# Fused retention, latent attention, hybrid mixer and MLP blocks over 256 tokens

A Trainium2 kernel in raw Bass, and a series of changes to it. Each change is traced through the code, then its result is given.

The kernel streams weight blocks from HBM through a six-slot `raw` buffer, splits each into a high and a low part in the four-slot rings `whi` and `wlo`, and multiplies with three matmuls per product. `stream_plan` fixes the order of the weight blocks and of the `ada` blocks, which the vector engine sums into accumulators that `ada_done` turns into modulation and gate values. Small jobs wait in the queue `side`, and `gemm` runs them between its blocks through `step_jobs()`. Most activations live in one `arena` whose columns are laid out anew for each stage. Each engine has a `Line` that records instructions with the semaphore counts they wait for; on a line with `steps`, a call without `free=True` also waits for everything recorded earlier on that line.

## The inputs

The reference program's inputs, by name, type and shape:

~~~text
x: float32 [1, 256, 2048]
c: float32 [1, 2048]
positions: int32 [1, 256]
ada_w: float32 [2, 2048, 6144]
ada_b: float32 [2, 6144]
norm_g: float32 [2, 2048]
ret_w_in: float32 [1, 2048, 12288]
ret_gn_g: float32 [1, 4096]
ret_w_out: float32 [1, 4096, 2048]
mla_w_in: float32 [1, 2048, 3136]
mla_q_norm_g: float32 [1, 512]
mla_w_uq: float32 [1, 512, 3072]
mla_kv_norm_g: float32 [1, 512]
mla_w_ukv: float32 [1, 512, 4096]
mla_w_out: float32 [1, 2048, 2048]
final_norm_g: float32 [2048]
attn_norm_2: float32 [1, 2048]
w_in_2: float32 [1, 2048, 5632]
sgu_w_2: float32 [1, 8, 128, 128]
sgu_b_2: float32 [1, 8, 128]
conv_w_2: float32 [1, 3, 768]
q_norm_2: float32 [1, 64]
k_norm_2: float32 [1, 64]
w_out_2: float32 [1, 2048, 2048]
mlp_norm_2: float32 [1, 2048]
w_mlp_in_2: float32 [1, 2048, 8192]
w_mlp_out_2: float32 [1, 8192, 2048]
~~~

## The kernel

This version passes the check below. Parts that the changes do not touch are left out, as marked.

~~~python
from collections import deque
from contextlib import ExitStack
import numpy as np
import concourse.bass as bass
from concourse import mybir
F32 = mybir.dt.float32
F32R = mybir.dt.float32r
I32 = mybir.dt.int32
ALU = mybir.AluOpType
ACT = mybir.ActivationFunctionType
AX_X = mybir.AxisListType.X
P = 128
D = 2048
EPS = 1e-6
RAW = 6
RING = 4
POOLED = 256
TAIL = 1
AHEAD = 20
PHASES = [range(4 * i, 4 * i + 4) for i in range(4)]
NEG = -1e30
PI = float(np.pi)
PI_IN = 3.1415925
MAGIC = 12582912.0
C1 = 6.28125
C2 = float(np.float32(2.0 * np.pi - C1))
C2 = float((np.array([C2], np.float32).view(np.uint32) & np.uint32(0xFFFFF000)).view(np.float32)[0])
C3 = float(np.float32(2.0 * np.pi - C1 - C2))
COLS = {}
# ... lines 30 to 34 left out
NCOL = _at
K_ID, K_MLA, K_FREQ, K_D, K_B2 = 0, 128, 384, 544, 544 + 2048
NCONST = K_B2 + 3 * 384
class Count:
    def __init__(self, handle, step=1):
        self.handle, self.step, self.n = handle, step, 0
class Line:
    def __init__(self, count, steps=False):
        self.count, self.items, self.steps = count, [], steps
    def __call__(self, fn, *waits, inc=True, count=None, free=False):
        tok = None
        if self.steps and not free and self.count.n:
            waits += ((self.count, self.count.n),)
        c = (count or self.count) if inc else None
        if c is not None:
            c.n += c.step
            tok = (c, c.n)
        self.items.append((fn, [w for w in waits if w is not None], c))
        return tok
    def play(self, eng):
        seen = {}
        for fn, waits, c in self.items:
            for s, v in waits:
                if seen.get(s, 0) < v:
                    eng.wait_ge(s.handle, v)
                    seen[s] = v
            ins = fn(eng)
            if c is not None:
                ins.then_inc(c.handle, c.step)
def stream_plan():
    w = [("w", "ret_in", g * 16 + kb, 1024) for kbs in PHASES for g in range(5) for kb in kbs]
    first = len(w)
    for p in range(1, 4):
        w += [("w", "ret_in", p * 48 + i, 1024) for i in range(32 if p == 1 else 0, 48)]
        if p >= 2:
            w += [("w", "ret_out", (p - 2) * 32 + i, 1024) for i in range(32)]
    n0 = len(w)
    w += [("w", "mla_in", i, 1024) for i in range(16)]
    w += [("w", "mla_kr", 0, 1024)]
    w += [("w", "mla_in", 16 + i, 1024) for i in range(16)]
    def half(h):
        return ([("w", "uq_n", h * 4 + i, 1024) for i in range(4)] + [("w", "uq_r", h * 4 + i, 512) for i in range(4)]
                + [("w", "ukv_k", h * 4 + i, 1024) for i in range(4)] + [("w", "ukv_v", h * 4 + i, 1024) for i in range(4)])
    w += half(0)
    w += [("w", "mla_in", 32 + i, 1024) for i in range(16)]
    w += half(1)
    w += [("w", "mla_out", i, 1024) for i in range(32)]
    w += [("w", "in2", i, 1024) for i in range(48)]
# ... lines 83 to 86 left out
    two = [("w", "mlp2", i, 1024) for i in range(128)]
    w += one[0:16]
    for g in range(1, 8):
        w += one[g * 16:g * 16 + 16] + two[(g - 1) * 16:g * 16]
    w += two[112:128]
    ada = [("ada", 0, g, k) for g in range(4) for k in range(16)]
    plan, ada = ada[:AHEAD], ada[AHEAD:]
    for i in range(first):
        plan.append(w[i])
        while ada and 64 - len(ada) < AHEAD + (i + 1) * 4 / 5:
            plan.append(ada.pop(0))
    ada = [("ada", 0, g, k) for g in (4, 5) for k in range(16)]
    ada += [("ada", 1, g, k) for g in range(4) for k in range(16)]
    gate = [("ada", 1, g, k) for g in (4, 5) for k in range(16)]
    total = len(ada)
    for i, item in enumerate(w[first:]):
        plan.append(item)
        while ada and total - len(ada) < (i + 1) * total // (n0 - first - 8):
            plan.append(ada.pop(0))
        if n0 - first + 3 < i and gate:
            plan.append(gate.pop(0))
    assert not ada
    return plan
def fused_blocks(nc, ins, out):
    with ExitStack() as ctx:
        def sb(name, shape, dt=F32):
            return ctx.enter_context(nc.sbuf_tensor(name, shape, dt))
        def sem(name, step=1):
            return Count(ctx.enter_context(nc.semaphore(name)), step)
        raw = sb("raw", [P, RAW, 1024])
# ... lines 117 to 131 left out
        NA = 16860
        arena = sb("arena", [P, NA])
        ps = [ctx.enter_context(nc.psum_tensor(f"ps{i}", [P, 512], F32)) for i in range(8)]
# ... lines 135 to 155 left out
        def col(name, i=0, n=1):
            a = COLS[name][0] + i
            return cols[:, a:a + n]
        def load(i, dst, src, *waits):
            return sp(lambda e: e.dma_start(dst, src), *waits, count=s_in[i])
        free = deque((b, None) for b in range(8))
        def take():
            return free.popleft()
        def release(b, tok):
            free.append((b, tok))
# ... lines 166 to 169 left out
        ready = {}
        acc = {}
        side = deque()
        urgent = deque()
        def pump(upto, stop=None):
            while state["next"] < (stop or len(plan)) and (stop or state["w"] <= upto):
                n = state["next"]
                state["next"] += 1
                kind = plan[n][0]
                slot = n % RAW
                if kind == "w":
                    _, name, idx, ncol = plan[n]
                    r = raw[:, slot, 0:ncol]
                    t_in = sp(lambda e, r=r, s=ins[name][idx]: e.dma_start(r, s), *raw_read[slot], count=s_raw[slot])
                    i = state["w"]
                    state["w"] += 1
                    q = i % RING
                    hi, lo = whi[:, q, 0:ncol], wlo[:, q, 0:ncol]
                    t_hi = act(lambda e, hi=hi, r=r: e.activation(hi, r, ACT.Copy), t_in, ring_read[q])
                    line = pool if i < POOLED and i % 4 == 3 else dve
                    t_lo = line(lambda e, hi=hi, lo=lo, r=r: e.tensor_tensor(lo, r, hi.bitcast(F32), ALU.subtract),
                                t_hi, ring_read[q], free=True)
                    ready[i] = (q, t_hi, t_lo)
                    raw_read[slot] = (t_hi, t_lo)
                else:
                    _, layer, g, k = plan[n]
                    r = raw[:, slot, :]
                    t_in = sp(lambda e, r=r, s=ins["ada"][layer, g, k]: e.dma_start(r, s), *raw_read[slot], count=s_raw[slot])
                    raw_read[slot] = (ada_block(layer, g, k, r, t_in),)
        def ada_block(layer, g, k, r, t_in):
            while k == 0 and urgent:
                urgent.popleft()[1]()
            m = acc.get("n", 0)
            bufs = late_accs if layer and g > 3 else accs
            main, other = bufs[m % 2], bufs[(m + 1) % 2]
            second = k > 2 and k % 2 == 1
            a = other if second else main
            ck = cact[:, k:k + 1]
            if k in (0, 3):
                t = dve(lambda e: e.tensor_scalar(a, r, ck, None, ALU.mult), t_in, t_cact, acc.get(("read", k == 3)), acc.get("late"), free=True)
            else:
                t = dve(lambda e: e.scalar_tensor_tensor(out=a, in0=r, scalar=ck, in1=a, op0=ALU.mult, op1=ALU.add),
                        t_in, acc["t", second], free=True)
            acc["t", second] = t
            if k == 15:
                ts = dve(lambda e: e.tensor_tensor(main, main, other, ALU.add), t, acc["t", False])
                acc["read", False] = ts
                urgent.append((state["used"] + (1 if layer == 0 and g < 4 else 3), lambda: ada_done(layer, g, main, ts)))
                acc["n"] = m + 1
            return t
        def ada_done(layer, g, a, t):
            if g < 4:
                o = mod[:, layer, 0:2, 4 * g:4 * g + 4]
                a0 = COLS["ada_b"][0] + layer * 48
                bc = cols[:, a0:a0 + 32].rearrange("p (c j) -> p c j", c=2)[:, :, 4 * g:4 * g + 4]
            else:
                o = mod[:, layer, 2, 8 * (g - 4):8 * g - 24]
                bc = col("ada_b", layer * 48 + 32 + 8 * (g - 4), 8)
            if layer == 0 and g < 4:
                b, w = take()
                for j in range(8):
# ... lines 231 to 251 left out
            mod_tok[layer, g] = tb
        def gate_rows(layer, j, *waits):
            b, w = take()
            for i in range(4):
                gs = gsc[:, i % 2, :]
                t = dve(lambda e, gs=gs, i=i: e.tensor_scalar(gs, ones[:, :], mod[:, layer, 2, 4 * j + i:4 * j + i + 1], None, ALU.mult),
                        mod_tok[layer, 4 + j // 2], acc.get(("g", i % 2)))
                acc["g", i % 2] = tm = pe(lambda e, gs=gs, i=i: e.matmul(ps[b][:, i * P:(i + 1) * P], gs, ident[:, :], start=True, stop=True), t, w)
            gate_tok[layer] = act(lambda e: e.activation(gate[:, j * 512:j * 512 + 512], ps[b][:, :], ACT.Copy), tm, *waits)
            release(b, gate_tok[layer])
        at_tok = [[None] * 16 for _ in range(2)]
# ... lines 263 to 270 left out
        def drain():
            while urgent:
                urgent.popleft()[1]()
            while side:
                job = side.popleft()
                if job:
                    job()
        def next_block(held=0):
# ... lines 279 to 281 left out
            return ready.pop(i)
        def gemm(slot, kbs, ncol, evac, tail=TAIL):
            order = [(n, tb) for tb in range(2) for n in range(ncol // 512)]
            got = {key: take() for key in order}
            kbs = list(kbs)
            head = len(kbs) - tail
            toks = {}
            def mm(key, kb, q, m, t_w, first, last, inc):
                n, tb = key
                b, w = got[key]
                xs = (ahi, alo, ahi)[m][:, slot, kb, tb * P:(tb + 1) * P]
                ws = (whi, whi, wlo)[m][:, q, n * 512:n * 512 + 512]
                return pe(lambda e: e.matmul(ps[b][:, :], xs, ws, start=first, stop=last),
                          w if first else None, t_w, at_tok[slot][kb], inc=inc)
            for i in range(head):
                q, t_hi, t_lo = next_block()
                kb = kbs[i]
                for tb in range(2):
                    for m in range(3):
                        for key in order:
                            if key[1] == tb:
                                tok = mm(key, kb, q, m, t_lo if m == 2 else t_hi, i == 0 and m == 0, False,
                                         m == 2 and key == order[-1])
                ring_read[q] = at_read[slot][kb] = tok
                step_jobs()
            blocks = [next_block(j) for j in range(tail)]
            for c, key in enumerate(order):
                for j, (q, t_hi, t_lo) in enumerate(blocks):
                    kb = kbs[head + j]
                    for m in range(3):
                        end = j == tail - 1 and m == 2
                        tok = mm(key, kb, q, m, t_lo if m == 2 else t_hi, head + j == 0 and m == 0, end,
                                 m == 2 and (end or key == order[-1]))
                    if key == order[-1]:
                        ring_read[q] = at_read[slot][kb] = tok
                toks[key] = tok
                if 0 < c < tail:
                    step_jobs()
            evac({k: v[0] for k, v in got.items()}, toks)
            step_jobs()
        def gemm_t(slot, kbs, evac):
            got = [take() for _ in range(4)]
            last = len(kbs) - 1
            for i, kb in enumerate(kbs):
                q, t_hi, t_lo = next_block()
                xh, xl = ahi[:, slot, kb, :], alo[:, slot, kb, :]
                for m, (xs, ws) in enumerate(((xh, whi), (xl, whi), (xh, wlo))):
                    for c in range(8):
                        b, w = got[c // 2]
                        tok = pe(lambda e, b=b, xs=xs, ws=ws, c=c, m=m, i=i, q=q: e.matmul(
                            ps[b][:, (c % 2) * 256:(c % 2) * 256 + 256], ws[:, q, c * P:(c + 1) * P], xs,
                            start=(i == 0 and m == 0 and c % 2 == 0), stop=(i == last and m == 2), skip_group_check=True),
                            w if i == 0 and m == 0 else None, t_lo if m == 2 else t_hi, at_tok[slot][kb],
                            inc=(m == 2 and c == 7))
                ring_read[q] = tok
                at_read[slot][kb] = tok
                if i != last:
                    step_jobs()
            evac([b for b, _ in got], tok)
            step_jobs()
        def xpose(blocks, *waits):
            b, w = take()
            for i, s in enumerate(blocks):
                tok = pe(lambda e, i=i, s=s: e.transpose(ps[b][:, i * P:(i + 1) * P], s, ident[:, :]),
                         w, t_id, *waits, inc=(i == len(blocks) - 1))
            return b, tok
        def split_at(slot, kb0, nb, b, tok, scale=None):
# ... lines 349 to 364 left out
        def rstd_of(dst, src, n, *waits):
            w = dst.shape[-1]
            t = pool(lambda e: e.tensor_scalar(dst, src, 1.0 / n, EPS, ALU.mult, ALU.add), *waits)
            return pool(lambda e: e.tensor_tensor(dst, dst, mhalf[:, 0:w], ALU.pow), t, t_mhalf)
        def square(o, tb, c, src, junk, *waits):
            N["sq", o, tb, c] = act(lambda e: e.activation(junk, src, ACT.Square, accum_out=stat[:, o + 4 * tb + c:o + 4 * tb + c + 1]), *waits)
# ... lines 371 to 376 left out
        def norm_diag(o):
            diagonals(stat[:, o + 10:o + 12], rstd_of(stat[:, o + 10:o + 12], stat[:, o + 8:o + 10], D, mean_square(o)))
        def norm_turn(k2):
# ... lines 380 to 387 left out
            return b, tok
        def norm_at(slot, k2, layer=None, scale=None, tmp=None, turned=None):
            b, tok = turned or norm_turn(k2)
            if layer is None:
                split_at(slot, 2 * k2, 2, b, tok, lambda j: scale[:, 2 * k2 + j:2 * k2 + j + 1])
                return
            tt = tmp[:, (k2 % 2) * 512:(k2 % 2) * 512 + 512]
            for j in range(2):
                kb = 2 * k2 + j
                o, src = tt[:, j * 256:j * 256 + 256], ps[b][:, j * 256:j * 256 + 256]
                a, s = mod[:, layer, 1, kb:kb + 1], mod[:, layer, 0, kb:kb + 1]
                waits = (tok, mod_tok[layer, kb // 4], N.get(("tmp", k2 % 2)))
                if k2 % 2:
                    t0 = act(lambda e, o=o, src=src, a=a, s=s: e.activation(o, src, ACT.Identity, scale=a, bias=s), *waits)
# ... lines 402 to 404 left out
            hi, lo = (a[:, slot, 2 * k2:2 * k2 + 2, :].rearrange("p a b -> p (a b)") for a in (ahi, alo))
            t1 = act(lambda e: e.activation(hi, tt, ACT.Copy), t0, at_read[slot][2 * k2], at_read[slot][2 * k2 + 1])
            t2 = dve(lambda e: e.tensor_tensor(lo, tt, hi.bitcast(F32), ALU.subtract), t1)
            N["tmp", k2 % 2] = at_tok[slot][2 * k2] = at_tok[slot][2 * k2 + 1] = t2
        def rope(dst, src, tok, heads, half, tabs, tb, scr, war=None):
            n = heads * half
            v = src[:, 0:2 * n].rearrange("p (h c d) -> p h c d", h=heads, c=2)
            d = dst.rearrange("p (h c d) -> p h c d", h=heads, c=2)
            s = [scr[:, i * 512:i * 512 + 2 * n].rearrange("p (h c d) -> p h c d", h=heads, c=2) for i in range(2)]
            for i, (o, t) in enumerate(zip(s, tabs)):
                f = t[:, tb, :].unsqueeze(1).unsqueeze(1).to_broadcast([P, heads, 2, half])
                t_s = dve(lambda e, o=o, f=f: e.tensor_tensor(o, v, f, ALU.mult), tok, N["rope"], free=i == 1)
            dve(lambda e: e.tensor_tensor(d[:, :, 0, :], s[0][:, :, 0, :], s[1][:, :, 1, :], ALU.subtract), t_s, war)
            t = dve(lambda e: e.tensor_tensor(d[:, :, 1, :], s[0][:, :, 1, :], s[1][:, :, 0, :], ALU.add), t_s, war, free=True)
            return t_s, t
        def attend(heads, masks, scale, nm, dn, S, ET, st, scores, values):
            def stage1():
                for third in range(3):
                    b, w = take()
                    hs = heads if third == 0 else heads[2 * third - 2:2 * third]
                    nk = P if third == 0 else 256
                    qs = slice(0, P) if third == 0 else slice(P, 256)
                    for i, h in enumerate(hs):
                        ops = scores(h, qs, slice(0, nk))
                        for j, (l, r, rdy) in enumerate(ops):
                            tok = pe(lambda e, b=b, i=i, j=j, l=l, r=r, nk=nk, m=len(ops): e.matmul(
                                ps[b][:, i * nk:(i + 1) * nk], l, r, start=(j == 0), stop=(j == m - 1)),
                                w, *rdy, inc=(i == len(hs) - 1 and j == len(ops) - 1))
                    n = len(hs)
                    sv = S[:, third, :].rearrange("p (h k) -> p h k", h=n)
                    mk = masks[0 if third == 0 else 1].unsqueeze(1).to_broadcast([P, n, nk])
# ... lines 436 to 458 left out
        K = ins["consts"]
# ... lines 460 to 522 left out
        L = {}
        def qk_evac(banks, toks):
            for n in range(2):
                for tb in range(2):
                    b = banks[n, tb]
                    t_b, L["rp", n] = rope(rp[:, n, tb, :], ps[b], toks[n, tb], 2, 128, (cos128, sin128), tb, scr, L.get(("rpT", n)))
                    release(b, t_b)
        def qk_turn(n, j):
            blocks = [rp[:, n, tb, (2 * j + i) * P:(2 * j + i + 1) * P] for i in range(2) for tb in range(2)]
            b, tok = xpose(blocks, L["rp", n])
# ... lines 533 to 535 left out
            release(b, L["qkT", n, j])
        def v_evac(banks, toks):
            for tb in range(2):
                for n in range(2):
# ... lines 540 to 542 left out
                    release(b, L["v"])
        def g_evac(banks, toks):
            for tb in range(2):
                for n in range(2):
# ... lines 547 to 549 left out
                    release(b, L["sg"])
        def ret_scores(p, h):
            b, w = take()
            for lo_, n, q0 in ((0, 256, 0), (256, 128, 128)):
                for c in range(2):
                    tok = pe(lambda e, lo_=lo_, n=n, q0=q0, c=c: e.matmul(
                        ps[b][:, lo_:lo_ + n], kT[:, 2 * h + c, q0:q0 + P], qT[:, 2 * h + c, q0:q0 + n],
                        start=(c == 0), stop=(c == 1)), w, L["qkT", 0, h], L["qkT", 1, h], inc=(q0 == 128 and c == 1))
            L["scores"] = tok
            dt = dtab[:, 2 * p + h, :]
            t = dve(lambda e: e.tensor_tensor(sT[:, h, 0:256], ps[b][:, 0:256], dt, ALU.mult), tok, t_D, L.get(("sTr", h)))
            L["sT", h] = dve(lambda e: e.tensor_tensor(sT[:, h, 256:384], ps[b][:, 256:384], dt[:, 0:P], ALU.mult), tok)
            release(b, L["sT", h])
        def ret_values(p, h):
            hs = slice(h * 512, h * 512 + 512)
            for tb in range(2):
# ... lines 566 to 579 left out
                release(b, t)
                L["z", tb] = dve(lambda e, tb=tb: e.tensor_tensor(sg[:, tb, hs], yn[:, tb, :], sg[:, tb, hs], ALU.mult), t, L["sg"])
        def ret_turn(p, j):
            blocks = [sg[:, tb, (2 * j + i) * P:(2 * j + i + 1) * P] for i in range(2) for tb in range(2)]
            b, tok = xpose(blocks, L["z", 0], L["z", 1])
            L["zT"] = tok
            split_at(1, (p % 2) * 8 + 2 * j, 2, b, tok, lambda i: col("gn_g", p * 8 + 2 * j + i))
        def parts(ph, buf, name, done):
            def evac(banks, toks):
                for tb in range(2):
                    for n in range(2):
                        b, o = banks[n, tb], buf(n, tb)
                        if ph == 0:
                            t = act(lambda e, b=b, o=o: e.activation(o, ps[b][:, :], ACT.Copy), toks[n, tb])
                        else:
                            t = dve(lambda e, b=b, o=o: e.tensor_tensor(o, ps[b][:, :], o, ALU.add), toks[n, tb], L["part", name, n, tb], free=True)
                        L["part", name, n, tb] = t
                        release(b, t)
                        if ph == 3:
                            done(n, tb, o, t)
            return evac
        def qk_done(n, tb, o, t):
            L["rp", n] = rope(rp[:, n, tb, :], o, t, 2, 128, (cos128, sin128), tb, scr, L.get(("rpT", n)))[1]
        def v_done(n, tb, o, t):
            L["v"] = t
        def v_next_done(n, tb, o, t):
            L["v next"] = t
        def v_copy():
            for tb in range(2):
                L["v"] = L["v copied"] = act(lambda e, tb=tb: e.activation(v[:, tb, :], v_next[:, tb, :], ACT.Copy), L["v next"], L["pv"])
        def g_done(n, tb, o, t):
            L["sg"] = act(lambda e: e.activation(o, o, ACT.Silu), t)
        def qk_part(n, tb):
            return (qT, kT)[n].rearrange("p a b -> p (a b)")[:, tb * 512:tb * 512 + 512]
        v_next = gate.rearrange("p (a b) -> p a b", a=2)
        def qk_next(n, tb):
            return dtab.rearrange("p a b -> p (a b)")[:, (2 * n + tb) * 512:(2 * n + tb) * 512 + 512]
        qk_turns = [lambda n=n, j=j: qk_turn(n, j) for n, j in ((0, 0), (1, 0), (0, 1), (1, 1))]
        def cols_of(buf):
            return lambda n, tb: buf[:, tb, n * 512:n * 512 + 512]
        ytmp = scr
        Y = {"n": 0}
        def residual(layer, g, summed=None):
            def evac(banks, toks):
                adds = []
                def add():
                    tb, c, cs, tmp, t = adds.pop(0)
                    Y["x", tb, c] = Y["add", c % 2] = L["x"] = dve(
                        lambda e: e.tensor_tensor(x[:, tb, cs], x[:, tb, cs], tmp, ALU.add), t, Y.get(("x", tb, c)), free=True)
                    if summed:
                        summed(tb, c, cs, L["x"])
                for tb in range(2):
                    for n in range(2):
                        b, c = banks[n, tb], 2 * g + n
                        cs = slice(c * 512, c * 512 + 512)
                        tmp = Y["tmp"][:, n * 512:n * 512 + 512]
                        if len(adds) == 2:
                            add()
                        t = dve(lambda e, b=b, cs=cs, tmp=tmp: e.tensor_tensor(tmp, ps[b][:, :], gate[:, cs], ALU.mult),
                                toks[n, tb], gate_tok[layer], Y.get(("add", n)), free=(tb, n) != (0, 0))
                        release(b, t)
                        adds.append((tb, c, cs, tmp, t))
                        Y["g"] = t
                while adds:
                    add()
            return evac
        def sums0(tb, c, cs, t):
            square(16, tb, c, x[:, tb, cs], qT.rearrange("p a b -> p (a b)")[:, 0:512], t, L["scores"], N.get("junk0"))
            N["junk0"] = N["sq", 16, tb, c]
        Y["tmp"] = ytmp
        for ph, kbs in enumerate(PHASES):
            for name, buf, done in (("qk", qk_part, qk_done), ("v", cols_of(v), v_done), ("g", cols_of(sg), g_done),
                                    ("qk next", qk_next, qk_done), ("v next", cols_of(v_next), v_next_done)):
                if ph < 3 and name == "v next":
                    side += at0(ph + 1)
                gemm(0, kbs, 1024, parts(ph, buf, name, done))
                if ph == 3 and name == "qk":
                    side += [None] * 3 + qk_turns
            drain()
        t_D = load(6, dtab, K[:, K_D:K_D + 2048].rearrange("p (a b) -> p a b", a=8), L["rp", 0], L["rp", 1])
        for p in range(4):
            if p >= 2:
                gemm(0, range(16), 1024, qk_evac)
                side += [None] * 3 + qk_turns
                gemm(0, range(16), 1024, v_evac)
            if p:
                gemm(0, range(16), 1024, g_evac)
            if p == 2:
                side += [lambda j=j: gate_rows(0, j, L["v copied"]) for j in range(4)]
            side += [None] * 2 * (p == 0) + [lambda h=h, p=p: ret_scores(p, h) for h in range(2)]
            side += [None] + [lambda h=h, p=p: ret_values(p, h) for h in range(2)]
            if p == 0:
                side += [v_copy] + qk_turns[:2]
            if p == 2:
                for g in range(2):
                    gemm(1, range(16), 1024, residual(0, g))
                drain()
            side += [None] * (0 if p == 0 else 4) + [lambda j=j, p=p: ret_turn(p, j) for j in range(4)]
            if p == 0:
                side += qk_turns[2:]
        for g in range(2):
            gemm(1, range(8), 1024, residual(0, g))
        drain()
        for g in range(2):
            gemm(1, range(8, 16), 1024, residual(0, g, sums0), 1 + g)
        drain()
        R1 = Region()
        R1.off = base
        sg1 = R1(2, 1024)
        rows = R1(2, 1024)
        qT1, kT1 = R1(8, 256), rows.rearrange("p a b -> p (a b)").rearrange("p (a b) -> p a b", a=8)
        v1 = R1(2, 1024)
        qr, qrT = R1(2, 512), R1(4, 256)
        kr = R1(2, P)
        ET = R1(3, 512)
        scr1 = ET.rearrange("p a b -> p (a b)")[:, 0:1024]
        R1a = Region()
        S, krE, krO = R1a(3, 512), R1a(256), R1a(256)
        nm1, dn1 = R1(2, 16), R1(2, 16)
        st1 = R1(8)
        htmp1 = S.rearrange("p a b -> p (a b)")[:, 0:1024]
        norm_diag(16)
        M = {}
        late_accs = [v1.rearrange("p a b -> p (a b)")[:, i * 1024:i * 1024 + 1024] for i in range(2)]
        acc["late"] = acc["read", True]
        def c_evac(banks, toks):
            M["xn"] = t_xn = at_tok[1][15]
            pool(lambda e: e.memset(krE, 0.0), t_xn)
            M["kr0"] = pool(lambda e: e.memset(krO, 0.0), t_xn)
            for n in range(2):
                for tb in range(2):
                    b = banks[n, tb]
                    o = rows[:, tb, n * 512:n * 512 + 512]
                    i = n * 2 + tb
                    t = act(lambda e, b=b, o=o: e.activation(o, ps[b][:, :], ACT.Copy), toks[n, tb], t_xn)
                    t2 = act(lambda e, b=b, i=i: e.activation(S[:, 0, :], ps[b][:, :], ACT.Square, accum_out=st1[:, i:i + 1]), M.get("sq"))
                    M["sq"] = t2
                    release(b, t2)
            M["r"] = rstd_of(st1[:, 4:8], st1[:, 0:4], 512, M["sq"])
        def c_scale(n):
            for tb in range(2):
                o = rows[:, tb, n * 512:n * 512 + 512]
                i = n * 2 + tb
                M["rows", n, tb] = dve(lambda e, o=o, i=i: e.tensor_scalar(o, o, st1[:, 4 + i:5 + i], None, ALU.mult), M["r"])
        def c_turn(n, j):
            blocks = [rows[:, tb, n * 512 + (2 * j + i) * P:n * 512 + (2 * j + i + 1) * P] for i in range(2) for tb in range(2)]
            b, tok = xpose(blocks, M["rows", n, 0], M["rows", n, 1])
            M["rowsT"] = tok
            split_at(0, 4 * n + 2 * j, 2, b, tok, lambda i: col(("qn_g", "kvn_g")[n], 2 * j + i))
        def krope():
            b, w = take()
            q, t_hi, t_lo = next_block()
            for kb in range(16):
                for m, (xs, ws) in enumerate(((ahi, whi), (alo, whi), (ahi, wlo))):
                    tok = pe(lambda e, xs=xs, ws=ws, kb=kb, m=m: e.matmul(
                        ps[b][0:64, 0:256], ws[:, q, kb * 64:kb * 64 + 64], xs[:, 1, kb, :],
                        start=(kb == 0 and m == 0), stop=(kb == 15 and m == 2)), w, t_hi, t_lo, at_tok[1][kb],
                        inc=(kb == 15 and m == 2))
            ring_read[q] = tok
            M["krow"] = act(lambda e: e.activation(scr1[0:64, 0:256], ps[b][0:64, 0:256], ACT.Copy), tok, M["xn"])
            release(b, M["krow"])
# ... lines 741 to 759 left out
        def g1_evac(h):
            def evac(banks, toks):
                for tb in range(2):
                    for n in range(2):
                        b = banks[n, tb]
                        M["sg", h] = act(lambda e, b=b, n=n, tb=tb: e.activation(sg1[:, tb, n * 512:n * 512 + 512], ps[b][:, :], ACT.Silu), toks[n, tb], M.get("zT"))
                        release(b, M["sg", h])
            return evac
        def heads_evac(name, dst, last):
            def evac(banks, tok):
                for j, b in enumerate(banks):
                    o = dst[:, 2 * j:2 * j + 2, :].rearrange("p a b -> p (a b)")
                    if j % 2:
                        M[name, 1] = t = act(lambda e, b=b, o=o: e.activation(o, ps[b][:, :], ACT.Copy), tok, M.get(last), M["rowsT"])
                    else:
                        M[name, 0] = t = dve(lambda e, b=b, o=o: e.tensor_copy(o, ps[b][:, :]), tok, M.get(last), M["rowsT"])
                    release(b, t)
            return evac
        def qr_evac(banks, toks):
            for tb in range(2):
                b = banks[0, tb]
                t_b, M["qr"] = rope(qr[:, tb, :], ps[b], toks[0, tb], 8, 32, (cos32, sin32), tb, scr1, M.get("qrT_read"))
                release(b, t_b)
        def qr_turn(j):
            blocks = [qr[:, tb, (2 * j + i) * P:(2 * j + i + 1) * P] for i in range(2) for tb in range(2)]
            b, tok = xpose(blocks, M["qr"])
            M["qrT_read"] = tok
            M["qrT"] = act(lambda e: e.activation(qrT[:, 2 * j:2 * j + 2, :].rearrange("p a b -> p (a b)"), ps[b][:, :], ACT.Copy), tok, M.get("scores"))
            release(b, M["qrT"])
        def v1_evac(banks, toks):
            for tb in range(2):
                for n in range(2):
# ... lines 792 to 795 left out
        A = {}
        def mla_scores(h, qs, ks):
            rdy = (M["q", 0], M["q", 1], M["k", 0], M["k", 1], M["qrT"], M["krT"])
            return [(qT1[:, h, qs], kT1[:, h, ks], rdy),
                    (qrT[:, h // 2, qs], (krE, krO)[h % 2][:, ks], ())]
        def mla_values(half, quad):
            def values(parts, rdy):
                dn = dn1[:, :, quad * 4:quad * 4 + 4]
                t_r = dve(lambda e: e.reciprocal(dn, dn), *rdy)
                M["scores"] = A["S", 2]
                for tb in range(2):
# ... lines 807 to 817 left out
                    for i in range(4):
                        hh = quad * 4 + i
                        z = sg1[:, tb, hh * P:(hh + 1) * P]
                        M["z"] = dve(lambda e, b=b, i=i, tb=tb, z=z, hh=hh: e.scalar_tensor_tensor(
                            out=z, in0=ps[b][:, i * P:(i + 1) * P], scalar=dn1[:, tb, hh:hh + 1], in1=z, op0=ALU.mult, op1=ALU.mult),
                            tok, t_r, M["sg", half])
                    release(b, M["z"])
            return values
        def z_turn(half, j):
            blocks = [sg1[:, tb, (2 * j + i) * P:(2 * j + i + 1) * P] for i in range(2) for tb in range(2)]
            b, tok = xpose(blocks, M["z"])
            M["zT"] = tok
            split_at(half, (8 if half == 0 else 0) + 2 * j, 2, b, tok)
        def mla_half(half):
            att = [attend(list(range(4 * quad, 4 * quad + 4)), (mmask[:, P:256], mmask[:, :]), 192.0 ** -0.5,
                          nm1[:, :, quad * 4:quad * 4 + 4], dn1[:, :, quad * 4:quad * 4 + 4], S, ET, A, mla_scores, mla_values(half, quad))
                   for quad in range(2)]
            turn = [lambda j=j: z_turn(half, j) for j in range(4)]
            return [att[0][0], None, att[0][1], None, att[0][2], att[1][0], turn[0], turn[1], att[1][1], None, att[1][2], None, None, turn[2], turn[3]]
        for k2 in range(2):
            norm_at(1, k2, layer=1, tmp=htmp1)
        side += [lambda k2=k2: norm_at(1, k2, layer=1, tmp=htmp1) for k2 in range(2, 8)]
        gemm(1, range(16), 1024, c_evac)
        side += [None, lambda: c_scale(0), lambda: c_scale(1), lambda: c_turn(0, 0), lambda: c_turn(0, 1), lambda: c_turn(1, 0), lambda: c_turn(1, 1)]
        krope()
        side += [krope_rows, None, kr_turn]
        gemm(1, range(16), 1024, g1_evac(0))
        drain()
        for half in range(2):
            gemm_t(0, range(0, 4), heads_evac("q", qT1, "scores"))
            gemm(0, range(0, 4), 512, qr_evac)
            side += [None] * 3 + [lambda j=j: qr_turn(j) for j in range(2)]
            if half == 1:
                side += [lambda j=j: gate_rows(1, j, Y["g"]) for j in range(4)]
            gemm_t(0, range(4, 8), heads_evac("k", kT1, "scores"))
            gemm(0, range(4, 8), 1024, v1_evac)
            drain()
            side += mla_half(half)
            if half == 0:
                gemm(1, range(16), 1024, g1_evac(1))
                drain()
        Y["tmp"] = qr.rearrange("p a b -> p (a b)")
        fg = qT1.rearrange("p a b -> p (a b)")
        xf = v1.rearrange("p a b -> p (a b)")
        def sums1(tb, c, cs, t):
            i = 2 * tb + c % 2
            o = xf[:, i * 512:i * 512 + 512]
            square(32, tb, c, x[:, tb, cs], S[:, 0, :], t, A["S", 2], N.get("junk1"))
            t = pool(lambda e: e.tensor_tensor(o, x[:, tb, cs], fg[:, cs], ALU.mult), t, t_fg, M["pv"], N.get(("xf", i)))
            square(48, tb, c, o, o, t)
            N["junk1"] = N["sq", 32, tb, c]
            N["xf", i] = N["sq", 48, tb, c]
        for half in range(2):
            for g in range(2):
                gemm(half, range(8, 16) if half == 0 else range(0, 8), 1024, residual(1, g, sums1 if half else None), 1 + g)
# ... lines 873 to 910 left out
        B = {}
# ... lines 912 to 923 left out
        def copies(*moves):
            def evac(banks, toks):
                for tb in range(2):
                    for n in range(2):
                        if (n, tb) not in banks:
                            continue
                        b = banks[n, tb]
                        for mn, cs, dst, name, war in moves:
                            if mn == n:
                                B[name] = t = act(lambda e, b=b, cs=cs, d=dst(tb): e.activation(d, ps[b][:, cs], ACT.Copy),
                                                  toks[n, tb], L["x"], B.get(war))
                        release(b, t)
# ... lines 936 to 1009 left out
        def ya_turn(j):
# ... lines 1011 to 1013 left out
            split_at(1, 2 * j, 2, b, tok)
        def cx_evac(n_c, c_cols, n_x, x_cols, dst_cols, other=None):
            def evac(banks, toks):
                for tb in range(2):
                    bc, bx = banks[n_c, tb], banks[n_x, tb]
                    z = zz[:, tb, dst_cols]
                    t = act(lambda e, bc=bc, z=z: e.activation(z, ps[bc][:, c_cols], ACT.Copy), toks[n_c, tb], B["qkT"])
                    t = dve(lambda e, bx=bx, z=z: e.tensor_tensor(z, z, ps[bx][:, x_cols], ALU.mult), t, toks[n_x, tb])
                    B["z", tb] = t
                    release(bx, t)
                    if n_c != n_x:
                        release(bc, t)
                    if other is not None:
                        bo = banks[1, tb]
                        B["b0"] = act(lambda e, bo=bo, tb=tb: e.activation(bb[:, tb, 0:512], ps[bo][:, :], ACT.Copy), toks[1, tb])
                        release(bo, B["b0"])
# ... lines 1030 to 1049 left out
        side += [None, lambda: gating(0), lambda: gating(1), None, None, lambda: ya_turn(0), lambda: ya_turn(1)]
        gemm(0, range(16), 512, copies((0, slice(0, 256), lambda tb: bb[:, tb, 512:768], "b1", "qkT"),
                                       (0, slice(256, 512), lambda tb: v2[:, tb, 512:768], "v1", None)))
        drain()
        for third in range(3):
# ... lines 1055 to 1057 left out
            a, b, c = attend(list(range(4 * g, 4 * g + 4)), (bmask[:, g, 0:P], bmask[:, g, P:384]), 0.125,
                             nm2[:, :, g, :], dn2[:, :, g, :], S2, ET2, A2, c_scores, c_values(g))
            side += [a, None, b, None, c, None]
        side += [mixture, None, None, None] + [lambda j=j: yc_turn(j) for j in range(3)]
        gemm(0, range(16), 1024, cx_evac(0, full, 1, full, slice(0, 512)))
        gemm(0, range(16), 1024, cx_evac(0, slice(0, 256), 0, slice(256, 512), slice(512, 768), other=True))
        drain()
        B["zp0"] = pool(lambda e: e.memset(zp, 0.0), A2["ET", 2])
        side += [None] + [lambda f=f: conv_turn(f) for f in range(6)]
        Y["x"] = L["x"]
        def add_x(g, final=False, summed=None):
            def evac(banks, toks):
                for tb in range(2):
                    for n in range(2):
                        b = banks[n, tb]
                        cs = slice(g * 1024 + n * 512, g * 1024 + n * 512 + 512)
                        key = ("x", tb, 2 * g + n)
                        Y[key] = L["x"] = dve(lambda e, b=b, cs=cs, tb=tb: e.tensor_tensor(x[:, tb, cs], ps[b][:, :], x[:, tb, cs], ALU.add),
                                              toks[n, tb], Y[key], Y["x"], free=True)
                        release(b, L["x"])
                        if summed:
                            summed(tb, 2 * g + n, cs, L["x"])
                        if final:
                            L["out"] = sp(lambda e, cs=cs, tb=tb: e.dma_start(out[0, tb * P:(tb + 1) * P, cs], x[:, tb, cs]), L["x"], count=s_out)
            return evac
        def sums2(tb, c, cs, t):
            square(16, tb, c, x[:, tb, cs], S2[:, 0, :], t, A2["ET", 2], N.get("junk2"))
            N["junk2"] = N["sq", 16, tb, c]
        order = list(range(0, 4)) + list(range(10, 16)) + list(range(4, 10))
        for g in range(2):
            gemm(1, order, 1024, add_x(g, summed=sums2), 1 + g)
        drain()
        norm_diag(16)
# ... lines 1091 to 1095 left out
        U = {}
        def u_evac(g):
            def evac(banks, toks):
                for tb in range(2):
                    for n in range(2):
                        b = banks[n, tb]
                        o = u[:, g % 2, tb, n * 512:n * 512 + 512]
                        t = act(lambda e, b=b, o=o: e.activation(o, ps[b][:, :], ACT.Relu), toks[n, tb], U.get(("uT", g % 2)))
                        release(b, t)
                        U["u", g] = pool(lambda e, o=o: e.tensor_tensor(o, o, o, ALU.mult), t)
# ... lines 1106 to 1129 left out
        def _(eng):
            act.play(eng)
# ... lines 1132 to 1140 left out
def constants():
# ... lines 1142 to 1160 left out
    return k
def tiles(w, groups, kbs=None):
    kb = w.shape[0] // P
    w3 = w.reshape(kb, P, w.shape[1])
# ... lines 1165 to 1208 left out
    def colm(v):
        return v.reshape(-1, P).T
# ... lines 1211 to 1222 left out
def kernel(**inputs):
# ... lines 1224 to 1227 left out
    for name, a in layout(inputs).items():
        arrays[f"in_{name}"] = a
        ins[name] = nc.dram_tensor(f"in_{name}", a.shape, mb.dt.from_np(a.dtype), kind="ExternalInput").ap()
    out = nc.dram_tensor("out_0", (1, 256, D), mb.dt.float32, kind="ExternalOutput").ap()
# ... lines 1232 to 1235 left out
~~~

## The check

Each version is built for the chip and then run in the instruction-level simulator with its race detector on. The run must end, and the outputs must be finite and agree with the reference within bounds. A version can fail by a data race (a PSUM bank conflict among them), a semaphore race, a deadlock, NaN or inf, wrong values, a read of memory that it has not written, or a refusal by the build. The simulator fills memory that was never written with NaN and refuses most reads of bytes that still belong to an earlier tile.

## Change 1, to the kernel above

~~~diff
--- before.py
+++ after.py
@@ -206,7 +206,7 @@
             a = other if second else main
             ck = cact[:, k:k + 1]
             if k in (0, 3):
-                t = dve(lambda e: e.tensor_scalar(a, r, ck, None, ALU.mult), t_in, t_cact, acc.get(("read", k == 3)), acc.get("late"), free=True)
+                t = dve(lambda e: e.tensor_scalar(a, r, ck, None, ALU.mult), t_in, t_cact, acc.get(("read", k == 3)), free=True)
             else:
                 t = dve(lambda e: e.scalar_tensor_tensor(out=a, in0=r, scalar=ck, in1=a, op0=ALU.mult, op1=ALU.add),
                         t_in, acc["t", second], free=True)
@@ -411,11 +411,11 @@
             v = src[:, 0:2 * n].rearrange("p (h c d) -> p h c d", h=heads, c=2)
             d = dst.rearrange("p (h c d) -> p h c d", h=heads, c=2)
             s = [scr[:, i * 512:i * 512 + 2 * n].rearrange("p (h c d) -> p h c d", h=heads, c=2) for i in range(2)]
-            for i, (o, t) in enumerate(zip(s, tabs)):
+            for o, t in zip(s, tabs):
                 f = t[:, tb, :].unsqueeze(1).unsqueeze(1).to_broadcast([P, heads, 2, half])
-                t_s = dve(lambda e, o=o, f=f: e.tensor_tensor(o, v, f, ALU.mult), tok, N["rope"], free=i == 1)
+                t_s = dve(lambda e, o=o, f=f: e.tensor_tensor(o, v, f, ALU.mult), tok, N["rope"])
             dve(lambda e: e.tensor_tensor(d[:, :, 0, :], s[0][:, :, 0, :], s[1][:, :, 1, :], ALU.subtract), t_s, war)
-            t = dve(lambda e: e.tensor_tensor(d[:, :, 1, :], s[0][:, :, 1, :], s[1][:, :, 0, :], ALU.add), t_s, war, free=True)
+            t = dve(lambda e: e.tensor_tensor(d[:, :, 1, :], s[0][:, :, 1, :], s[1][:, :, 0, :], ALU.add), t_s, war)
             return t_s, t
         def attend(heads, masks, scale, nm, dn, S, ET, st, scores, values):
             def stage1():
@@ -592,7 +592,7 @@
                         if ph == 0:
                             t = act(lambda e, b=b, o=o: e.activation(o, ps[b][:, :], ACT.Copy), toks[n, tb])
                         else:
-                            t = dve(lambda e, b=b, o=o: e.tensor_tensor(o, ps[b][:, :], o, ALU.add), toks[n, tb], L["part", name, n, tb], free=True)
+                            t = dve(lambda e, b=b, o=o: e.tensor_tensor(o, ps[b][:, :], o, ALU.add), toks[n, tb], L["part", name, n, tb])
                         L["part", name, n, tb] = t
                         release(b, t)
                         if ph == 3:
~~~

The change drops the `acc.get("late")` wait from the first write of each accumulator in `ada_block`, and removes `free=True` from three vector instructions in `rope` and `parts`. Two things are to be checked: whether the first write through `late_accs` into `v1` is still ordered after every earlier access to those arena bytes, and whether every wait that `rope` and `parts` now gain can be met.

`n0` is 80 + 16 + 80 + 80 = 256, so block (1, 4, 0) stands behind stream block 260. Block 260 takes `ring_read[0]`, which block 256 sets inside `gemm(1, range(16), 1024, c_evac)`, so the first write of `late_accs` is recorded after the two `norm_at` calls before that `gemm`. For `k2 == 1` their chain runs from `tok` on the tensor engine through `t0` and `t1` on the scalar engine to `t2`, a vector call without `free=True`. `tok` follows every retention matmul, and the Trainium skill's PSUM page states that matmuls complete in program order. `t2` waits for all earlier vector instructions and for the scalar count at `t1`. The write sits behind `t2` in the vector queue, and `t2` touches no byte of `v1`. The Pool calls printed up to there work on `raw`, `whi`, `wlo`, `stat` and `mhalf`, and the `dtab` load is covered by `t_D`, a wait of an earlier vector call. The dropped token dates from a read of the earlier accumulators.

`__call__` appends `(self.count, self.count.n)` before `c.n += c.step`. Each new wait in `rope` and `parts` thus counts only increments of instructions ahead in the same queue, none of which waits for a later one. Every such wait is met.

Verdict: it passes the check.

Result: the version passed the check.

## Change 2, on top of change 1

~~~diff
--- before.py
+++ after.py
@@ -14,8 +14,8 @@
 EPS = 1e-6
 RAW = 6
 RING = 4
+TAIL = 1
 POOLED = 256
-TAIL = 1
 AHEAD = 20
 PHASES = [range(4 * i, 4 * i + 4) for i in range(4)]
 NEG = -1e30
@@ -96,15 +96,12 @@
         while ada and 64 - len(ada) < AHEAD + (i + 1) * 4 / 5:
             plan.append(ada.pop(0))
     ada = [("ada", 0, g, k) for g in (4, 5) for k in range(16)]
-    ada += [("ada", 1, g, k) for g in range(4) for k in range(16)]
-    gate = [("ada", 1, g, k) for g in (4, 5) for k in range(16)]
+    ada += [("ada", 1, g, k) for g in range(6) for k in range(16)]
     total = len(ada)
     for i, item in enumerate(w[first:]):
         plan.append(item)
         while ada and total - len(ada) < (i + 1) * total // (n0 - first - 8):
             plan.append(ada.pop(0))
-        if n0 - first + 3 < i and gate:
-            plan.append(gate.pop(0))
     assert not ada
     return plan
 def fused_blocks(nc, ins, out):
@@ -200,8 +197,7 @@
             while k == 0 and urgent:
                 urgent.popleft()[1]()
             m = acc.get("n", 0)
-            bufs = late_accs if layer and g > 3 else accs
-            main, other = bufs[m % 2], bufs[(m + 1) % 2]
+            main, other = accs[m % 2], accs[(m + 1) % 2]
             second = k > 2 and k % 2 == 1
             a = other if second else main
             ck = cact[:, k:k + 1]
@@ -621,27 +617,19 @@
         Y = {"n": 0}
         def residual(layer, g, summed=None):
             def evac(banks, toks):
-                adds = []
-                def add():
-                    tb, c, cs, tmp, t = adds.pop(0)
-                    Y["x", tb, c] = Y["add", c % 2] = L["x"] = dve(
-                        lambda e: e.tensor_tensor(x[:, tb, cs], x[:, tb, cs], tmp, ALU.add), t, Y.get(("x", tb, c)), free=True)
-                    if summed:
-                        summed(tb, c, cs, L["x"])
                 for tb in range(2):
                     for n in range(2):
-                        b, c = banks[n, tb], 2 * g + n
-                        cs = slice(c * 512, c * 512 + 512)
-                        tmp = Y["tmp"][:, n * 512:n * 512 + 512]
-                        if len(adds) == 2:
-                            add()
+                        b = banks[n, tb]
+                        cs = slice(g * 1024 + n * 512, g * 1024 + n * 512 + 512)
+                        tmp = Y["tmp"][:, (Y["n"] % 2) * 512:(Y["n"] % 2) * 512 + 512]
+                        Y["n"] += 1
                         t = dve(lambda e, b=b, cs=cs, tmp=tmp: e.tensor_tensor(tmp, ps[b][:, :], gate[:, cs], ALU.mult),
-                                toks[n, tb], gate_tok[layer], Y.get(("add", n)), free=(tb, n) != (0, 0))
+                                toks[n, tb], gate_tok[layer])
                         release(b, t)
-                        adds.append((tb, c, cs, tmp, t))
+                        L["x"] = dve(lambda e, cs=cs, tb=tb, tmp=tmp: e.tensor_tensor(x[:, tb, cs], x[:, tb, cs], tmp, ALU.add), t)
                         Y["g"] = t
-                while adds:
-                    add()
+                        if summed:
+                            summed(tb, 2 * g + n, cs, L["x"])
             return evac
         def sums0(tb, c, cs, t):
             square(16, tb, c, x[:, tb, cs], qT.rearrange("p a b -> p (a b)")[:, 0:512], t, L["scores"], N.get("junk0"))
@@ -662,21 +650,19 @@
                 gemm(0, range(16), 1024, qk_evac)
                 side += [None] * 3 + qk_turns
                 gemm(0, range(16), 1024, v_evac)
+                if p == 2:
+                    side += [lambda j=j: gate_rows(0, j, L["v copied"]) for j in range(4)]
             if p:
                 gemm(0, range(16), 1024, g_evac)
-            if p == 2:
-                side += [lambda j=j: gate_rows(0, j, L["v copied"]) for j in range(4)]
             side += [None] * 2 * (p == 0) + [lambda h=h, p=p: ret_scores(p, h) for h in range(2)]
             side += [None] + [lambda h=h, p=p: ret_values(p, h) for h in range(2)]
             if p == 0:
-                side += [v_copy] + qk_turns[:2]
+                side += [v_copy] + qk_turns
             if p == 2:
                 for g in range(2):
                     gemm(1, range(16), 1024, residual(0, g))
                 drain()
             side += [None] * (0 if p == 0 else 4) + [lambda j=j, p=p: ret_turn(p, j) for j in range(4)]
-            if p == 0:
-                side += qk_turns[2:]
         for g in range(2):
             gemm(1, range(8), 1024, residual(0, g))
         drain()
@@ -700,8 +686,6 @@
         htmp1 = S.rearrange("p a b -> p (a b)")[:, 0:1024]
         norm_diag(16)
         M = {}
-        late_accs = [v1.rearrange("p a b -> p (a b)")[:, i * 1024:i * 1024 + 1024] for i in range(2)]
-        acc["late"] = acc["read", True]
         def c_evac(banks, toks):
             M["xn"] = t_xn = at_tok[1][15]
             pool(lambda e: e.memset(krE, 0.0), t_xn)
@@ -841,14 +825,13 @@
         side += [None, lambda: c_scale(0), lambda: c_scale(1), lambda: c_turn(0, 0), lambda: c_turn(0, 1), lambda: c_turn(1, 0), lambda: c_turn(1, 1)]
         krope()
         side += [krope_rows, None, kr_turn]
+        side += [lambda j=j: gate_rows(1, j, Y["g"]) for j in range(4)]
         gemm(1, range(16), 1024, g1_evac(0))
         drain()
         for half in range(2):
             gemm_t(0, range(0, 4), heads_evac("q", qT1, "scores"))
             gemm(0, range(0, 4), 512, qr_evac)
             side += [None] * 3 + [lambda j=j: qr_turn(j) for j in range(2)]
-            if half == 1:
-                side += [lambda j=j: gate_rows(1, j, Y["g"]) for j in range(4)]
             gemm_t(0, range(4, 8), heads_evac("k", kT1, "scores"))
             gemm(0, range(4, 8), 1024, v1_evac)
             drain()
@@ -1064,16 +1047,13 @@
         drain()
         B["zp0"] = pool(lambda e: e.memset(zp, 0.0), A2["ET", 2])
         side += [None] + [lambda f=f: conv_turn(f) for f in range(6)]
-        Y["x"] = L["x"]
         def add_x(g, final=False, summed=None):
             def evac(banks, toks):
                 for tb in range(2):
                     for n in range(2):
                         b = banks[n, tb]
                         cs = slice(g * 1024 + n * 512, g * 1024 + n * 512 + 512)
-                        key = ("x", tb, 2 * g + n)
-                        Y[key] = L["x"] = dve(lambda e, b=b, cs=cs, tb=tb: e.tensor_tensor(x[:, tb, cs], ps[b][:, :], x[:, tb, cs], ALU.add),
-                                              toks[n, tb], Y[key], Y["x"], free=True)
+                        L["x"] = dve(lambda e, b=b, cs=cs, tb=tb: e.tensor_tensor(x[:, tb, cs], ps[b][:, :], x[:, tb, cs], ALU.add), toks[n, tb], L["x"])
                         release(b, L["x"])
                         if summed:
                             summed(tb, 2 * g + n, cs, L["x"])
~~~

The change streams all layer 1 `ada` groups earlier into `accs`, moves both `gate_rows` batches and two `qk_turns` forward, and serializes `residual` and `add_x`. Two things are to be checked: whether `mod_tok` holds the entries each `gate_rows` call reads when it is called, and whether every `ret_turn` of `p == 0` is issued before the next `g_evac` overwrites `sg`.

The 128 entries of `ada` are paced over 256 − 80 − 8 = 168 stream blocks. Layer 0's 32 end behind block 121, and (1, 0, 0), whose `k == 0` runs pending `ada_done` jobs, stands behind block 123; `gate_rows(0, ...)` runs while blocks 128 to 143 are consumed. Layer 1's entries end behind block 247, and `drain()` empties `urgent` before `norm_diag(16)`. Every `mod_tok` entry exists.

At `p == 0` the drained `side` receives 2 + 2 + 1 + 2 + 1 + 4 + 4 = 16 entries, `ret_turn(0, 3)` last. The following `g_evac` gemm, with a tail of 1, calls `step_jobs()` 15 times, then `evac`, then once more. At one entry a call, `g_evac` is recorded before `ret_turn(0, 3)`. The Silu writes into `sg` can then name no token of those transposes; `L["zT"]` is still that of `j == 2`. The transposes read `sg` columns 768 to 1023, wait, besides older bank and identity tokens, only for the old `L["z", ...]`, and follow the gemm's last matmul directly. The tensor engine's reads and the scalar engine's writes of `sg` in the arena are unordered.

Verdict: it fails with a data race.

Result: the version failed with a data race.

~~~text
RaceCondition: Single-core race (core 0)
WRITE(arena) without proper synchronization with prior op READ(arena) which is PE instruction #1275, but this WRITE is only synchronized with PE instructions through #1268.
Prior Instruction I-12147 :  PE Matmult out=[dt.float32@ps1_set:[[512, 128], [1, 128]]] in=[dt.float32@ident_set:[[128, 128], [1, 128]], dt.float32@arena_set+14720:[[16860, 128], [1, 128]]] start_tensor_calc=True stop_tensor_calc=True is_transpose=True tile_size=(128, 128) tile_position=(0, 0) 
Current Instruction I-3117 : ACT Activation wait:S[s_pe]>=186 out=[dt.float32@arena_set+14464:[[16860, 128], [1, 512]]] in=[dt.float32@ps4_set:[[512, 128], [1, 512]], 0, 1, 0] func=ActivationFunctionType.Silu  update:S[s_act]++1
~~~

## Change 3, on top of change 1

~~~diff
--- before.py
+++ after.py
@@ -14,8 +14,8 @@
 EPS = 1e-6
 RAW = 6
 RING = 4
+TAIL = 1
 POOLED = 256
-TAIL = 1
 AHEAD = 20
 PHASES = [range(4 * i, 4 * i + 4) for i in range(4)]
 NEG = -1e30
@@ -96,15 +96,12 @@
         while ada and 64 - len(ada) < AHEAD + (i + 1) * 4 / 5:
             plan.append(ada.pop(0))
     ada = [("ada", 0, g, k) for g in (4, 5) for k in range(16)]
-    ada += [("ada", 1, g, k) for g in range(4) for k in range(16)]
-    gate = [("ada", 1, g, k) for g in (4, 5) for k in range(16)]
+    ada += [("ada", 1, g, k) for g in range(6) for k in range(16)]
     total = len(ada)
     for i, item in enumerate(w[first:]):
         plan.append(item)
         while ada and total - len(ada) < (i + 1) * total // (n0 - first - 8):
             plan.append(ada.pop(0))
-        if n0 - first + 3 < i and gate:
-            plan.append(gate.pop(0))
     assert not ada
     return plan
 def fused_blocks(nc, ins, out):
@@ -200,8 +197,7 @@
             while k == 0 and urgent:
                 urgent.popleft()[1]()
             m = acc.get("n", 0)
-            bufs = late_accs if layer and g > 3 else accs
-            main, other = bufs[m % 2], bufs[(m + 1) % 2]
+            main, other = accs[m % 2], accs[(m + 1) % 2]
             second = k > 2 and k % 2 == 1
             a = other if second else main
             ck = cact[:, k:k + 1]
@@ -621,27 +617,19 @@
         Y = {"n": 0}
         def residual(layer, g, summed=None):
             def evac(banks, toks):
-                adds = []
-                def add():
-                    tb, c, cs, tmp, t = adds.pop(0)
-                    Y["x", tb, c] = Y["add", c % 2] = L["x"] = dve(
-                        lambda e: e.tensor_tensor(x[:, tb, cs], x[:, tb, cs], tmp, ALU.add), t, Y.get(("x", tb, c)), free=True)
-                    if summed:
-                        summed(tb, c, cs, L["x"])
                 for tb in range(2):
                     for n in range(2):
-                        b, c = banks[n, tb], 2 * g + n
-                        cs = slice(c * 512, c * 512 + 512)
-                        tmp = Y["tmp"][:, n * 512:n * 512 + 512]
-                        if len(adds) == 2:
-                            add()
+                        b = banks[n, tb]
+                        cs = slice(g * 1024 + n * 512, g * 1024 + n * 512 + 512)
+                        tmp = Y["tmp"][:, (Y["n"] % 2) * 512:(Y["n"] % 2) * 512 + 512]
+                        Y["n"] += 1
                         t = dve(lambda e, b=b, cs=cs, tmp=tmp: e.tensor_tensor(tmp, ps[b][:, :], gate[:, cs], ALU.mult),
-                                toks[n, tb], gate_tok[layer], Y.get(("add", n)), free=(tb, n) != (0, 0))
+                                toks[n, tb], gate_tok[layer])
                         release(b, t)
-                        adds.append((tb, c, cs, tmp, t))
+                        L["x"] = dve(lambda e, cs=cs, tb=tb, tmp=tmp: e.tensor_tensor(x[:, tb, cs], x[:, tb, cs], tmp, ALU.add), t)
                         Y["g"] = t
-                while adds:
-                    add()
+                        if summed:
+                            summed(tb, 2 * g + n, cs, L["x"])
             return evac
         def sums0(tb, c, cs, t):
             square(16, tb, c, x[:, tb, cs], qT.rearrange("p a b -> p (a b)")[:, 0:512], t, L["scores"], N.get("junk0"))
@@ -675,8 +663,6 @@
                     gemm(1, range(16), 1024, residual(0, g))
                 drain()
             side += [None] * (0 if p == 0 else 4) + [lambda j=j, p=p: ret_turn(p, j) for j in range(4)]
-            if p == 0:
-                side += qk_turns[2:]
         for g in range(2):
             gemm(1, range(8), 1024, residual(0, g))
         drain()
@@ -700,8 +686,6 @@
         htmp1 = S.rearrange("p a b -> p (a b)")[:, 0:1024]
         norm_diag(16)
         M = {}
-        late_accs = [v1.rearrange("p a b -> p (a b)")[:, i * 1024:i * 1024 + 1024] for i in range(2)]
-        acc["late"] = acc["read", True]
         def c_evac(banks, toks):
             M["xn"] = t_xn = at_tok[1][15]
             pool(lambda e: e.memset(krE, 0.0), t_xn)
@@ -841,14 +825,13 @@
         side += [None, lambda: c_scale(0), lambda: c_scale(1), lambda: c_turn(0, 0), lambda: c_turn(0, 1), lambda: c_turn(1, 0), lambda: c_turn(1, 1)]
         krope()
         side += [krope_rows, None, kr_turn]
+        side += [lambda j=j: gate_rows(1, j, Y["g"]) for j in range(4)]
         gemm(1, range(16), 1024, g1_evac(0))
         drain()
         for half in range(2):
             gemm_t(0, range(0, 4), heads_evac("q", qT1, "scores"))
             gemm(0, range(0, 4), 512, qr_evac)
             side += [None] * 3 + [lambda j=j: qr_turn(j) for j in range(2)]
-            if half == 1:
-                side += [lambda j=j: gate_rows(1, j, Y["g"]) for j in range(4)]
             gemm_t(0, range(4, 8), heads_evac("k", kT1, "scores"))
             gemm(0, range(4, 8), 1024, v1_evac)
             drain()
@@ -1064,16 +1047,13 @@
         drain()
         B["zp0"] = pool(lambda e: e.memset(zp, 0.0), A2["ET", 2])
         side += [None] + [lambda f=f: conv_turn(f) for f in range(6)]
-        Y["x"] = L["x"]
         def add_x(g, final=False, summed=None):
             def evac(banks, toks):
                 for tb in range(2):
                     for n in range(2):
                         b = banks[n, tb]
                         cs = slice(g * 1024 + n * 512, g * 1024 + n * 512 + 512)
-                        key = ("x", tb, 2 * g + n)
-                        Y[key] = L["x"] = dve(lambda e, b=b, cs=cs, tb=tb: e.tensor_tensor(x[:, tb, cs], ps[b][:, :], x[:, tb, cs], ALU.add),
-                                              toks[n, tb], Y[key], Y["x"], free=True)
+                        L["x"] = dve(lambda e, b=b, cs=cs, tb=tb: e.tensor_tensor(x[:, tb, cs], ps[b][:, :], x[:, tb, cs], ALU.add), toks[n, tb], L["x"])
                         release(b, L["x"])
                         if summed:
                             summed(tb, 2 * g + n, cs, L["x"])
~~~

The change streams all layer 1 `ada` groups earlier into `accs`, moves layer 1's `gate_rows` forward, serializes `residual` and `add_x`, and deletes `side += qk_turns[2:]`. Two things are to be checked: whether `qT` and `kT` hold the right rows for both heads when `ret_scores` runs at `p == 1`, and whether `mod_tok[1, 4]` and `mod_tok[1, 5]` exist when `gate_rows(1, j, ...)` is called.

In phase 3 the four `qk_turns` fill `qT` and `kT` for `p == 0`; then `qk_done` for "qk next" leaves the rotated rows of `p == 1` in `rp`. At `p == 0`, `side += [v_copy] + qk_turns[:2]` queues (0, 0) and (1, 0) only. Both have `j == 0`, columns 0 to 255 of `rp`, which is head 0. The `qk_evac` gemm with its turns is under `if p >= 2:`, so after the deletion nothing turns head 1 for `p == 1`. `ret_scores(1, 1)` reads blocks 2 and 3 of `qT` and `kT` and waits for `L["qkT", 0, 1]` and `L["qkT", 1, 1]`, tokens recorded in phase 3, for which `ret_scores(0, 1)` waits as well. It neither stalls nor races: it weights the queries and keys of `p == 0` with row 3 of `dtab`.

The 128 `ada` entries end behind stream block 247, and the `drain()` before `norm_diag(16)` leaves none of their `ada_done` jobs pending. `gate_rows(1, ...)` is queued after `krope()` takes block 272, so both `mod_tok` entries exist. What remains is one retention head with scores of the wrong pass, which enter the residual as wrong values.

Verdict: it gives wrong values.

Result: the version gave wrong values.

~~~text
output 0 (1, 256, 2048): relative error 1.076e+00 (under 2e-2 is asked for); farthest at (0, 85, 244): -358.28790283203125 for 583.73095703125
~~~
